# A change to a kernel

A Trainium2 kernel in Tile. Each change is traced through the code before it is run; then its result is given, and at the end why.

## The inputs

From the reference program:

~~~python
D_MODEL = 1024
BATCH = 1
SEQ = 256
DEPTH = 2
EPS = 1e-6
CHUNK = 64
CONV_K = 4
GDN_HEADS = 4
GDN_HEAD_DIM = 128
GDN_DIM = GDN_HEADS * GDN_HEAD_DIM
SSM_HEADS = 8
SSM_HEAD_DIM = 64
SSM_INNER = SSM_HEADS * SSM_HEAD_DIM
SSM_GROUPS = 2
SSM_STATE = 128
SSM_CONV_DIM = SSM_INNER + 2 * SSM_GROUPS * SSM_STATE
MLA_HEADS = 4
MLA_Q_LORA = 512
MLA_KV_LORA = 256
MLA_NOPE = 128
MLA_ROPE = 64
MLA_V = 128
MLA_DIM = MLA_HEADS * MLA_V
ROPE_THETA = 10000.0
Q_BLOCK = 128
N_BRANCH = 3
FFN_DIM = 2816
N_EXPERTS = 8
TOP_K = 2
EXPERT_DIM = 3584
MOE_BLOCK = 256
N_DENSE = (DEPTH + 1) // 2
N_MOE = DEPTH // 2
IN_SPLITS = (
    3 * GDN_DIM,
    GDN_DIM,
    GDN_HEADS,
    GDN_HEADS,
    SSM_INNER,
    SSM_CONV_DIM,
    SSM_HEADS,
    MLA_Q_LORA,
    MLA_KV_LORA,
    MLA_ROPE,
    N_BRANCH * D_MODEL,
)
IN_DIM = sum(IN_SPLITS)
kernel_name = 'hybrid_gdn_ssd_mla_moe_block'
~~~

The reference program's inputs, by name, type and shape:

~~~text
x: float32 [1, 256, 1024]
c: float32 [1, 1024]
positions: int32 [1, 256]
w_ada: float32 [2, 1024, 6144]
b_ada: float32 [2, 6144]
w_in: float32 [2, 1024, 7504]
gdn_conv_w: float32 [2, 4, 1536]
gdn_a_log: float32 [2, 4]
gdn_dt_bias: float32 [2, 4]
gdn_norm_w: float32 [2, 128]
ssm_conv_w: float32 [2, 4, 1024]
ssm_conv_b: float32 [2, 1024]
ssm_a_log: float32 [2, 8]
ssm_dt_bias: float32 [2, 8]
ssm_d: float32 [2, 8]
ssm_norm_w: float32 [2, 512]
mla_q_norm_w: float32 [2, 512]
mla_w_uq: float32 [2, 512, 768]
mla_kv_norm_w: float32 [2, 256]
mla_w_uk: float32 [2, 256, 512]
mla_w_uv: float32 [2, 256, 512]
w_branch_a: float32 [2, 512, 1024]
w_branch_b: float32 [2, 512, 1024]
w_branch_c: float32 [2, 512, 1024]
w_out: float32 [2, 1024, 1024]
ffn_w_gate: float32 [1, 1024, 2816]
ffn_w_up: float32 [1, 1024, 2816]
ffn_w_down: float32 [1, 2816, 1024]
moe_router: float32 [1, 1024, 8]
moe_w_gate: float32 [1, 8, 1024, 3584]
moe_w_up: float32 [1, 8, 1024, 3584]
moe_w_down: float32 [1, 8, 3584, 1024]
final_norm_w: float32 [1024]
~~~

## The kernel

This version passes the check below. Parts that the changes do not touch are left out, as marked.

~~~python
import math
from contextlib import ExitStack
import numpy as np
import concourse.bass as bass
import concourse.tile as tile
from concourse import mybir
from concourse._compat import with_exitstack
F32 = mybir.dt.float32
F32R = mybir.dt.float32r
I32 = mybir.dt.int32
U32 = mybir.dt.uint32
AF = mybir.ActivationFunctionType
OP = mybir.AluOpType
AX = mybir.AxisListType
PSUM = bass.MemoryType.PSUM
P = 128
D = 1024
S = 256
NT = S // P
KD = D // P
DEPTH = 2
FFN = 2816
NE = 8
ED = 3584
EPS = 1e-6
BIG = 1e30
C_ID, C_U, C_MASK, C_MQ, C_FREQ, C_IOTA, C_SU, C_LVL, C_LT0 = 0, 128, 256, 384, 512, 544, 673, 801, 1697
NCST = 1825
PP_GCONV, PP_SCONV, PP_SBIAS, PP_GNW, PP_SNW, PP_QNW, PP_KNW, PP_ALOG, PP_DTB, PP_SD, PP_BADA = (
    0, 48, 80, 88, 89, 93, 97, 99, 111, 123, 127)
NPP = 127 + 48
# ... lines 32 to 50 left out
def trunk_kernel(ctx, tc, a, out, dbg=None):
    nc = tc.nc
    V, A, G, T = nc.vector, nc.scalar, nc.gpsimd, nc.tensor
    dbg = dbg or {}
    cp = ctx.enter_context(tc.tile_pool(name="cp", bufs=1))
    wp = ctx.enter_context(tc.tile_pool(name="wp", bufs=2))
    pp = ctx.enter_context(tc.tile_pool(name="pp", bufs=2, space=PSUM))
    cst = cp.tile([P, NCST], F32, name="cst")
    cT = cp.tile([P, KD], F32, name="cT")
    nc.scalar.dma_start(cT, a["c"])
    nc.scalar.dma_start(cst[:, :C_U], a["consts"][:, :C_U])
    xs = cp.tile([P, NT, D], F32, name="xs")
# ... lines 63 to 65 left out
    for l in range(DEPTH):
        t = cp.tile([P, NPP], F32, name=f"pv{l}")
        nc.scalar.dma_start(t, a["params"][l])
        pv.append(t)
    rt = cp.tile([P, KD, NE], F32, name="rt")
    nc.scalar.dma_start(rt, a["moe_router"][0].rearrange("(k p) n -> p k n", p=P))
    pos = cp.tile([P, NT], I32, name="pos")
# ... lines 73 to 75 left out
    U = cst[:, C_U:C_U + P]
    mask = cst[:, C_MASK:C_MASK + P]
    maskq = cst[:, C_MQ:C_MQ + P]
    ones = cp.tile([P, P], F32, name="ones")
    G.memset(ones, 1.0)
    sc_c = cp.tile([P, KD], F32, name="sc_c")
    A.activation(sc_c, cT, AF.Silu)
    hpool = tc.tile_pool(name="hp", bufs=1)
    hp_ = hpool.__enter__()
    hh = hp_.tile([P, KD, S], F32R, name="hh")
    hl = hp_.tile([P, KD, S], F32R, name="hl")
    def bc(ap, n):
        return ap.unsqueeze(2).to_broadcast([ap.shape[0], ap.shape[1], n])
    def tap(name, ap):
        if name in dbg:
            nc.gpsimd.dma_start(dbg[name], ap)
    def mm(o, l, r, start, stop):
        T.matmul(o, l, r, start=start, stop=stop, skip_group_check=True)
    def mm3(o, lh, ll, rh, rl, start, stop):
        mm(o, lh, rh, start, False)
        mm(o, lh, rl, False, False)
        mm(o, ll, rh, False, stop)
    nsm = [0]
    def small(w, name, dt=F32, bufs=2):
        return cp.tile([P, w], dt, name=name, tag=name, bufs=bufs)
    def rsqrt(y, v, scale, post=1.0):
        n = v.shape[-1]
        d = small(n, f"rsq_d{n}")
        V.tensor_scalar(d, v, scale, EPS, op0=OP.mult, op1=OP.add)
        si = small(n, f"rsq_i{n}", I32)
        V.tensor_scalar(si, d.bitcast(I32), 1, None, op0=OP.arith_shift_right)
# ... lines 107 to 121 left out
    extra = {}
    turn = [0]
    def raw_tile():
        own, more = 3, extra.get("bufs", 0)
        i = turn[0] % (own + more)
        turn[0] += 1
        if i < own:
            return wp.tile([P, 2048], F32, name="raw", tag="raw", bufs=own)
        return extra["pool"].tile([P, 2048], F32, name="raw", tag="rawx", bufs=more)
    ahead = []
    def load_raw(src, k, n, raw=None):
        raw = raw_tile() if raw is None else raw
        nc.sync.dma_start(raw[:, :k * n].rearrange("p (k n) -> p k n", k=k),
                          src.rearrange("(k p) n -> p k n", p=P))
        return raw
    def chunk(src, k, n):
# ... lines 138 to 140 left out
        for k0 in range(0, k, step):
            m = min(step, k - k0) * n
            hi = wp.tile([P, 1024], F32R, name="whi", tag="whi", bufs=3)
            lo = wp.tile([P, 1024], F32R, name="wlo", tag="wlo", bufs=3)
# ... lines 145 to 151 left out
    def mmtile():
        return pp.tile([P, 512], F32, name="mmt", tag="mm", bufs=4)
    def trtile():
        return pp.tile([P, 512], F32, name="trt", tag="sm", bufs=3)
    def smtile():
        return pp.tile([P, 512], F32, name="smt", tag="sm", bufs=3)
    def sstile():
        return pp.tile([P, 512], F32, name="sst", tag="ss", bufs=1)
    modc = [cp.tile([P, 48], F32, name=f"modc{l}") for l in range(DEPTH)]
    def ada_chunk(l, j):
        acc = wp.tile([P, 512], F32, name="acc", tag="acc", bufs=2)
        for half in range(2):
            raw = load_raw(a["w_ada"][l, half * 512:(half + 1) * 512, j * 512:(j + 1) * 512], 4, 512)
            for k in range(4):
                w = raw[:, k * 512:(k + 1) * 512]
                s = sc_c[:, half * 4 + k:half * 4 + k + 1]
                if half == 0 and k == 0:
                    V.tensor_scalar(acc, w, s, None, op0=OP.mult)
                else:
                    V.scalar_tensor_tensor(acc, w, s, acc, op0=OP.mult, op1=OP.add)
        bcol = pv[l][:, PP_BADA + 4 * j:PP_BADA + 4 * j + 4]
        kind = j // 2
        ps = mmtile()
        for b in range(4):
            mm(ps[:, b:b + 1], acc[:, b * P:(b + 1) * P], ones[:, 0:1], True, True)
        m = modc[l][:, 4 * j:4 * j + 4]
        V.scalar_tensor_tensor(m, ps[:, :4], 1.0 if kind in (1, 4) else 0.0, bcol, op0=OP.add, op1=OP.add)
        if kind == 2:
            V.tensor_scalar(m, m, 0.5, None, op0=OP.mult)
    def mod_row(dst, l, kind, c):
        ps = smtile()
        for b in range(4):
            j = kind * 8 + c * 4 + b
            mm(ps[:, b * P:(b + 1) * P], modc[l][:, j:j + 1].to_broadcast([P, P]), ident, True, True)
        A.activation(dst, ps, AF.Copy)
    def transposes(src, nblk, evac, pst=trtile):
        for b0 in range(0, nblk, 2):
            ps = pst()
            nb = min(2, nblk - b0)
            for j in range(nb):
                for t in range(NT):
                    T.transpose(ps[:, j * S + t * P:j * S + (t + 1) * P], src(t, b0 + j), ident)
            for j in range(nb):
                evac(b0 + j, ps[:, j * S:(j + 1) * S])
    def rms_scale(junk):
        ss = small(2 * NT, "ss")
        for c in range(2):
            for t in range(NT):
                A.activation(junk(t, c), xs[:, t, c * 512:(c + 1) * 512], AF.Square,
                             accum_out=ss[:, c * NT + t:c * NT + t + 1])
        V.tensor_add(ss[:, :NT], ss[:, :NT], ss[:, NT:])
        rs = small(NT, "rs")
        rsqrt(rs, ss[:, :NT], 1.0 / D)
        return rs
    def rms_rows(xn):
        rs = rms_scale(lambda t, c: xn[t][c])
        for t in range(NT):
            for c in range(2):
                V.tensor_scalar(xn[t][c], xs[:, t, c * 512:(c + 1) * 512], rs[:, t:t + 1], None, op0=OP.mult)
# ... lines 211 to 215 left out
        def finish(b, tmp):
            A.activation(hh[:, b], tmp, AF.Copy)
            V.tensor_sub(hl[:, b], tmp, hh[:, b].bitcast(F32))
        if between is None:
            def evac(b, ps):
                tmp = wt()
                A.activation(tmp, ps, AF.Identity, scale=col(isc, b), bias=col(ish, b))
                finish(b, tmp)
# ... lines 224 to 232 left out
    cosT = cp.tile([P, NT, 32], F32, name="cosT")
    sinT = cp.tile([P, NT, 32], F32, name="sinT")
    def rope_tables(pool):
        pf = small(NT, "posf")
        V.tensor_copy(pf, pos)
        tmp = lambda name: pool.tile([P, NT, 32], F32, name=name, tag="w2k", bufs=16)
# ... lines 239 to 260 left out
    def softplus(dst, x, n, pool):
        t = lambda nm: pool.tile([P, n], F32, name="sp_" + nm, tag="sp_" + nm, bufs=1)
        ax = t("a")
        V.scalar_tensor_tensor(ax, x, -1.0, x, op0=OP.mult, op1=OP.max)
        V.tensor_scalar(ax, ax, 80.0, None, op0=OP.min)
        e = t("e")
        A.activation(e, ax, AF.Exp, scale=-1.0)
        d = t("d")
        V.tensor_scalar(d, e, 2.0, None, op0=OP.add)
# ... lines 270 to 278 left out
        V.scalar_tensor_tensor(p, p, 1.0, s, op0=OP.add, op1=OP.mult)
        V.tensor_scalar(dst, x, 0.0, None, op0=OP.max)
        V.scalar_tensor_tensor(dst, p, 2.0, dst, op0=OP.mult, op1=OP.add)
    def mixer(l, ada, before=None):
        with tc.tile_pool(name=f"mx{l}", bufs=1, reuse_waits="tile") as mp, \
                tc.tile_pool(name=f"mb{l}", bufs=1, reuse_waits="tile", side="right") as bp, \
                tc.tile_pool(name=f"mc{l}", bufs=1, reuse_waits="tile", side="right") as qp:
            w2n = 16
            def wg(name, dt=F32):
                return mp.tile([P, 512], dt, name=name, tag="w2k", bufs=w2n)
            def wm(name, dt=F32):
                return qp.tile([P, 512], dt, name=name, tag="wm", bufs=9)
            def wz(name, dt=F32):
                return qp.tile([P, 512], dt, name=name, tag="wz", bufs=4)
            def c1(name, dt=F32):
                return bp.tile([P, S], dt, name=name, tag="c1k", bufs=20)
            def cl(name, dt=F32):
                return bp.tile([P, S], dt, name=name, tag="cl", bufs=12)
# ... lines 297 to 299 left out
            def next_ada():
                if ada:
                    ada_chunk(*ada.pop(0))
# ... lines 303 to 331 left out
            def tok_chunk(col0, n, src=None):
                pss = [mmtile(), mmtile()]
                for half in range(2):
                    w = (win if src is None else src)[half * 512:(half + 1) * 512, col0:col0 + n]
                    hi, lo = chunk(w, 4, n)
                    for t in range(NT):
                        for k in range(4):
                            kk = half * 4 + k
                            mm3(pss[t][:, :n], hh[:, kk, t * P:(t + 1) * P], hl[:, kk, t * P:(t + 1) * P], hi[k],
                                lo[k], kk == 0, kk == KD - 1)
                return pss
            h4 = lambda x: x.rearrange("p (h n) -> p h n", h=4)
            yh, yl = {}, {}
            def put_y(br, b, ps, nw):
                yh[br, b] = (cl if br == 2 else c1)("yh", F32R)
                yl[br, b] = (cl if br == 2 else c1)("yl", F32R)
                A.activation(yh[br, b], ps, AF.Copy, scale=nw)
                V.scalar_tensor_tensor(yl[br, b], ps, nw, yh[br, b].bitcast(F32), op0=OP.mult, op1=OP.subtract)
            sz = {}
            def z_chunk(nm, c0):
                pss = tok_chunk(c0, 512)
                for t in range(NT):
                    sz[nm, t] = wz("sz")
                    A.activation(sz[nm, t], pss[t], AF.Silu)
# ... lines 356 to 360 left out
            krr = mp.tile([P, NT, 64], F32, name="krr")
            spx = mp.tile([P, NT, 16], F32, name="spx")
# ... lines 363 to 381 left out
            def put_lat(nm, b, ps, nw):
                th, tl = cl("lh", F32R), cl("ll", F32R)
                lat[nm, b] = (th, tl)
                A.activation(th, ps, AF.Copy, scale=nw)
                V.scalar_tensor_tensor(tl, ps, nw, th.bitcast(F32), op0=OP.mult, op1=OP.subtract)
# ... lines 387 to 428 left out
            def put_rope(b, ps):
                r = cl("ropeT")
                A.activation(r, ps, AF.Copy)
                ropeT.append(r)
# ... lines 433 to 459 left out
            PT = {}
# ... lines 461 to 504 left out
            sp = mp.tile([P, NT * 16], F32, name="sp")
            softplus(sp, spx.rearrange("p t n -> p (t n)"), NT * 16, mp)
            sp3 = sp.rearrange("p (t n) -> p t n", t=NT)
            nega = mp.tile([P, 12], F32, name="nega")
            A.activation(nega, par[:, PP_ALOG:PP_ALOG + 12], AF.Exp)
            gad = mp.tile([P, NT, 12], F32, name="gad")
            for t in range(NT):
                V.scalar_tensor_tensor(gad[:, t], sp3[:, t, :12], -1.0, nega, op0=OP.mult, op1=OP.mult)
            beta = mp.tile([P, NT, 4], F32, name="beta")
# ... lines 514 to 518 left out
            gc = mp.tile([P, 4, 12], F32, name="gc")
            V.tensor_copy(gc, psc[:, :48])
            eg = mp.tile([P, 4], F32, name="eg")
            A.activation(eg, gc[:, 1, :4], AF.Exp)
            neg_eg = mp.tile([P, 4], F32, name="neg_eg")
            V.tensor_scalar(neg_eg, eg, -1.0, None, op0=OP.mult)
            kdd = mp.tile([P, 12], F32, name="kdd")
            V.tensor_sub(kdd, gc[:, 2], gc[:, 0])
            kde = mp.tile([P, 4], F32, name="kde")
            A.activation(kde, kdd[:, :4], AF.Exp)
            def decay(t, c0, n, dst, pst=smtile):
                ps = pst()
                for h in range(n):
                    mm(ps[:, h * P:(h + 1) * P], gad[:, t, c0 + h:c0 + h + 1].to_broadcast([P, P]), U, True, True)
                for h in range(n):
                    V.scalar_tensor_tensor(dst[:, h * P:(h + 1) * P], ps[:, h * P:(h + 1) * P],
                                           gc[:, t, c0 + h:c0 + h + 1], mask, op0=OP.subtract, op1=OP.min)
                A.activation(dst, dst, AF.Exp)
                return ps
# ... lines 538 to 564 left out
            def ssm_x(t):
                ps = sstile()
                for b in range(4):
                    T.transpose(ps[:, b * P:(b + 1) * P], xbc[b][:, t * P:(t + 1) * P], ident)
                Xd.append(wm("X"))
                V.tensor_mul(h8(Xd[t]), h8(ps), bc(sp3[:, t, 4:12], 64))
            def ssm_cb(g):
                ps = sstile()
                for i, (s_, l_) in enumerate(((0, 0), (0, 1), (1, 1))):
                    mm(ps[:, i * P:(i + 1) * P], xbc[4 + g][:, s_ * P:(s_ + 1) * P], xbc[6 + g][:, l_ * P:(l_ + 1) * P],
                       True, True)
                cbs.append(wm("cb"))
                A.activation(cbs[g][:, :384], ps[:, :384], AF.Copy)
            def ssm_m(g, t):
                E = wm("Es")
# ... lines 580 to 622 left out
            def ssm_step():
                if stages:
                    f, *ar = stages.pop(0)
                    f(*ar)
# ... lines 627 to 645 left out
            E = []
# ... lines 647 to 759 left out
            tg = bp.tile([P, NT, 3 * D], F32, name="tg")
# ... lines 761 to 784 left out
            def evac(b, ps):
                A.activation(hh[:, b], ps, AF.Copy)
                V.tensor_sub(hl[:, b], ps, hh[:, b].bitcast(F32))
            transposes(lambda t, b: mg[t][b // 4][:, (b % 4) * P:(b % 4 + 1) * P], KD, evac)
            for c in range(2):
# ... lines 790 to 793 left out
                for t in range(NT):
                    tmp = wg("ot")
                    V.tensor_mul(tmp, pss[t], g1)
                    G.tensor_add(xs[:, t, cs], xs[:, t, cs], tmp)
            tap(f"x1_{l}", xs)
    def dense_ffn(l, ada):
        with tc.tile_pool(name=f"ff{l}", bufs=1, reuse_waits="tile") as fp:
            make_hT(lambda name: fp.tile([P, 512], F32, name=name, tag="w2k", bufs=4),
                    lambda: fp.tile([P, S], F32, name="htmp", tag="cl", bufs=2), l, 3, 4)
            KF = FFN // P
            ah = fp.tile([P, KF, S], F32R, name="ah")
            al = fp.tile([P, KF, S], F32R, name="al")
            for c0 in range(0, FFN, 512):
                n = min(512, FFN - c0)
                res = []
                for nm in ("ffn_w_gate", "ffn_w_up"):
                    pss = [mmtile(), mmtile()]
                    for half in range(2):
                        hi, lo = chunk(a[nm][0, half * 512:(half + 1) * 512, c0:c0 + n], 4, n)
                        for t in range(NT):
                            for k in range(4):
                                kk = half * 4 + k
                                mm3(pss[t][:, :n], hh[:, kk, t * P:(t + 1) * P], hl[:, kk, t * P:(t + 1) * P], hi[k],
                                    lo[k], kk == 0, kk == KD - 1)
                    res.append(pss)
                acts = []
                for t in range(NT):
                    sg = fp.tile([P, 512], F32, name="sg", tag="sg", bufs=4)
                    A.activation(sg[:, :n], res[0][t][:, :n], AF.Silu)
                    V.tensor_mul(sg[:, :n], sg[:, :n], res[1][t][:, :n])
                    acts.append(sg)
                def evac(b, ps):
                    kk = c0 // P + b
                    A.activation(ah[:, kk], ps, AF.Copy)
                    V.tensor_sub(al[:, kk], ps, ah[:, kk].bitcast(F32))
                transposes(lambda t, b: acts[t][:, b * P:(b + 1) * P], n // P, evac)
# ... lines 830 to 832 left out
            for k0 in range(0, KF, 2):
                hi, lo = chunk(a["ffn_w_down"][0, k0 * P:(k0 + 2) * P, :], 2, D)
                for t in range(NT):
                    for k in range(2):
                        kk = k0 + k
                        for c in range(2):
                            cs = slice(c * 512, (c + 1) * 512)
                            mm3(pss[t][c], ah[:, kk, t * P:(t + 1) * P], al[:, kk, t * P:(t + 1) * P], hi[k][:, cs],
                                lo[k][:, cs], kk == 0, kk == KF - 1)
                if ada and k0 % 4 == 2:
                    ada_chunk(*ada.pop(0))
            while ada:
                ada_chunk(*ada.pop(0))
            for c in range(2):
                cs = slice(c * 512, (c + 1) * 512)
                g2 = fp.tile([P, 512], F32, name="g2", tag="g2", bufs=2)
                mod_row(g2, l, 5, c)
                for t in range(NT):
                    tmp = fp.tile([P, 512], F32, name="sg", tag="sg", bufs=4)
                    V.tensor_mul(tmp, pss[t][c], g2)
                    G.tensor_add(xs[:, t, cs], xs[:, t, cs], tmp)
            tap(f"x2_{l}", xs)
    def moe_src(nm, e):
        return a[nm][0, e] if isinstance(e, int) else a[nm][0, bass.ds(e, 1)].rearrange("o k n -> (o k) n")
    def gate_up(e, c):
        return [moe_src(nm, e)[half * 512:(half + 1) * 512, c * 512:(c + 1) * 512]
                for nm in ("moe_w_gate", "moe_w_up") for half in range(2)]
    NSHOT = 5
    def shot(pool, name, dt=F32):
        return pool.tile([P, 2048], dt, name=name, tag="shot", bufs=NSHOT)
    def moe(l):
        with tc.tile_pool(name=f"mw{l}", bufs=1, reuse_waits="tile", side="right") as xp, \
                tc.tile_pool(name=f"mo{l}", bufs=1, reuse_waits="tile") as mp:
            extra.update(pool=xp, bufs=4)
            srcs = [w for c in range(3) for w in gate_up(0, c)]
            ahead.extend(load_raw(w, 4, 512, shot(xp, "raw") if i < NSHOT else None) for i, w in enumerate(srcs))
            h2 = [mp.tile([P, NT, D], F32R, name="h2", tag="h2", bufs=2) for _ in range(2)]
            slot = mp.tile([P, NT, NE], F32, name="slot")
            wsel = mp.tile([P, NT, NE], F32, name="wsel")
            yac = mp.tile([P, NT, D], F32, name="yac")
            ovi = mp.tile([P, 4], I32, name="ovi")
            ovs = mp.tile([P, 3, 2, NT], F32, name="ovs")
            with tc.tile_pool(name=f"mr{l}", bufs=1, reuse_waits="tile") as rp:
                weights = route(l, rp, h2, slot, wsel, ovi, ovs)
                G.memset(yac, 0.0)
                weights()
            with tc.tile_pool(name=f"me{l}", bufs=1, reuse_waits="tile") as ep:
                add = lambda t, cs, ps: V.tensor_add(yac[:, t, cs], yac[:, t, cs], ps)
                pick = lambda e: (lambda t: slot[:, t, e:e + 1], lambda t: wsel[:, t, e:e + 1])
                for e in range(NE - 1):
                    expert(l, e, ep, xp, h2, *pick(e), add)
                overflow(l, ep, xp, h2, add, ovi, ovs)
                rows = {}
                def before_down():
                    g2 = rows["g2"] = mp.tile([P, NT, D], F32, name="g2", tag="h2", bufs=2)
                    for c in range(2):
                        mod_row(g2[:, 0, c * 512:(c + 1) * 512], l, 5, c)
                    nc.scalar.dma_start(g2[:, 1], a["final_w"])
                    for t in range(NT):
                        for c in range(2):
                            cs = slice(c * 512, (c + 1) * 512)
                            G.tensor_mul(yac[:, t, cs], yac[:, t, cs], g2[:, 0, cs])
                            G.tensor_add(xs[:, t, cs], xs[:, t, cs], yac[:, t, cs])
                def add_last(t, cs, ps):
                    V.tensor_mul(yac[:, t, cs], ps, rows["g2"][:, 0, cs])
                    V.tensor_add(xs[:, t, cs], xs[:, t, cs], yac[:, t, cs])
                expert(l, NE - 1, ep, xp, h2, *pick(NE - 1), add_last, before_down)
                o = mp.tile([P, NT, D], F32, name="o", tag="h2", bufs=2)
                rs = rms_scale(lambda t, c: o[:, t, c * 512:(c + 1) * 512])
                for t in range(NT):
                    for c in range(2):
                        cs = slice(c * 512, (c + 1) * 512)
                        V.scalar_tensor_tensor(o[:, t, cs], xs[:, t, cs], rs[:, t:t + 1], rows["g2"][:, 1, cs],
                                               op0=OP.mult, op1=OP.mult)
                        nc.sync.dma_start(out[t * P:(t + 1) * P, cs], o[:, t, cs])
            extra.clear()
    def route(l, rp, h2, slot, wsel, ovi, ovs):
        iota = cst[:, C_IOTA:C_IOTA + P]
        shc = lambda k: modc[l][:, 24 + k:25 + k]
        psb = smtile()
        for k in range(KD):
            mm(psb[:, :NE], shc(k).to_broadcast([P, P]), rt[:, k], k == 0, k == KD - 1)
        base = rp.tile([P, NE], F32, name="base")
        V.tensor_copy(base, psb[:, :NE])
        V.tensor_mul(rt, rt, bc(modc[l][:, 32:40], NE))
        junk = rp.tile([P, 512], F32, name="junk", tag="junk", bufs=2)
        rs = rms_scale(lambda t, c: junk)
        lg = sstile()
        for t in range(NT):
            xT = rp.tile([P, D], F32, name="xT", tag="xT", bufs=2)
            for c in range(2):
                ps = trtile()
                for b in range(4):
                    T.transpose(ps[:, b * P:(b + 1) * P], xs[:, t, (c * 4 + b) * P:(c * 4 + b + 1) * P], ident)
                A.activation(xT[:, c * 512:(c + 1) * 512], ps, AF.Copy)
            for k in range(KD):
                mm(lg[:, t * NE:(t + 1) * NE], xT[:, k * P:(k + 1) * P], rt[:, k], k == 0, k == KD - 1)
        lgs = rp.tile([P, NT, NE], F32, name="lgs")
        for t in range(NT):
            V.scalar_tensor_tensor(lgs[:, t], lg[:, t * NE:(t + 1) * NE], rs[:, t:t + 1], base, op0=OP.mult, op1=OP.add)
        tap("logits", lgs)
        for t in range(NT):
            A.activation(h2[0][:, t], xs[:, t], AF.Copy, scale=rs[:, t:t + 1])
        m8 = rp.tile([P, NT, 8], F32, name="m8")
        i8 = rp.tile([P, NT, 8], U32, name="i8")
# ... lines 938 to 941 left out
        i2 = rp.tile([P, NT, 2], F32, name="i2")
        V.tensor_copy(i2, i8[:, :, :2])
        oh = rp.tile([P, NT, 2, NE], F32, name="oh")
        V.tensor_tensor(oh.rearrange("p t j n -> p (t j) n"), iota[:, :NE].unsqueeze(1).to_broadcast([P, 2 * NT, NE]),
                        bc(i2.rearrange("p t j -> p (t j)"), NE), op=OP.is_equal)
        sel = rp.tile([P, NT, NE], F32, name="sel")
        V.tensor_add(sel, oh[:, :, 0], oh[:, :, 1])
        ps = sstile()
        mm(ps[:, 0:NE], cst[:, C_SU:C_SU + P], sel[:, 0], True, True)
        mm(ps[:, NE:2 * NE], cst[:, C_SU:C_SU + P], sel[:, 1], True, False)
        mm(ps[:, NE:2 * NE], ones, sel[:, 0], False, True)
        V.scalar_tensor_tensor(slot.rearrange("p t n -> p (t n)"), ps[:, :2 * NE], 1.0,
                               sel.rearrange("p t n -> p (t n)"), op0=OP.add, op1=OP.mult)
        def weights():
            for t in range(NT):
                V.scalar_tensor_tensor(h2[1][:, t], xs[:, t], rs[:, t:t + 1], h2[0][:, t].bitcast(F32), op0=OP.mult,
                                       op1=OP.subtract)
            e2 = rp.tile([P, NT], F32, name="e2")
            V.tensor_sub(e2, m8[:, :, 1], m8[:, :, 0])
            A.activation(e2, e2, AF.Exp)
            w = rp.tile([P, 2, NT], F32, name="w")
            V.tensor_scalar(w[:, 0], e2, 1.0, None, op0=OP.add)
            V.reciprocal(w[:, 0], w[:, 0])
            V.tensor_mul(w[:, 1], e2, w[:, 0])
            for t in range(NT):
                V.tensor_scalar(wsel[:, t], oh[:, t, 0], w[:, 0, t:t + 1], None, op0=OP.mult)
                V.scalar_tensor_tensor(wsel[:, t], oh[:, t, 1], w[:, 1, t:t + 1], wsel[:, t], op0=OP.mult, op1=OP.add)
            mm(ps[:, 2 * NE:3 * NE], ones, sel[:, 0], True, False)
            mm(ps[:, 2 * NE:3 * NE], ones, sel[:, 1], False, True)
            over = rp.tile([P, NE], F32, name="over")
            V.tensor_scalar(over, ps[:, 2 * NE:3 * NE], float(P), None, op0=OP.is_gt)
            rank = rp.tile([P, NE], F32, name="rank")
            G.memset(rank[:, 0:1], 0.0)
            for e in range(1, NE):
                G.tensor_add(rank[:, e:e + 1], rank[:, e - 1:e], over[:, e - 1:e])
            ovf = rp.tile([P, 4], F32, name="ovf")
            V.tensor_reduce(ovf[:, 0:1], over, axis=AX.X, op=OP.add)
            tmp8 = rp.tile([P, NE], F32, name="tmp8", tag="tmp8", bufs=2)
            for r in range(3):
                ohr = rp.tile([P, NE], F32, name="ohr", tag="ohr", bufs=2)
                V.scalar_tensor_tensor(ohr, rank, float(r), over, op0=OP.is_equal, op1=OP.mult)
                V.tensor_mul(tmp8, ohr, iota[:, :NE])
                V.tensor_reduce(ovf[:, r + 1:r + 2], tmp8, axis=AX.X, op=OP.add)
                for t in range(NT):
                    V.tensor_mul(tmp8, ohr, slot[:, t])
                    V.tensor_reduce(ovs[:, r, 0, t:t + 1], tmp8, axis=AX.X, op=OP.add)
                    V.tensor_mul(tmp8, ohr, wsel[:, t])
                    V.tensor_reduce(ovs[:, r, 1, t:t + 1], tmp8, axis=AX.X, op=OP.add)
                V.tensor_scalar(ovs[:, r, 0], ovs[:, r, 0], -float(P), None, op0=OP.add)
            V.tensor_copy(ovi, ovf)
        return weights
    def expert(l, e, ep, xp, h2, slot, wsel, add, before_down=None):
        Pm = ep.tile([P, NT, P], F32R, name="Pm", tag="Pm", bufs=2)
        for t in range(NT):
            V.tensor_scalar(Pm[:, t], cst[:, C_IOTA + 1:C_IOTA + P + 1], slot(t), None, op0=OP.is_equal)
        xh = ep.tile([P, KD, P], F32R, name="xh", tag="xh", bufs=2)
        xl = ep.tile([P, KD, P], F32R, name="xl", tag="xl", bufs=2)
        for k0 in range(0, KD, 4):
            ps = trtile()
            for k in range(4):
                for i in range(2):
                    for t in range(NT):
                        mm(ps[:, k * P:(k + 1) * P], h2[i][:, t, (k0 + k) * P:(k0 + k + 1) * P], Pm[:, t],
                           i == 0 and t == 0, i == 1 and t == NT - 1)
            tmp = ep.tile([P, 512], F32, name="sg", tag="sg", bufs=2)
            for k in range(4):
                A.activation(tmp[:, k * P:(k + 1) * P], ps[:, k * P:(k + 1) * P], AF.Identity,
                             scale=modc[l][:, 32 + k0 + k:33 + k0 + k], bias=modc[l][:, 24 + k0 + k:25 + k0 + k])
            fl = lambda x: x[:, k0:k0 + 4].rearrange("p k n -> p (k n)")
            A.activation(fl(xh), tmp, AF.Copy)
            V.tensor_sub(fl(xl), tmp, fl(xh).bitcast(F32))
        pst = trtile()
        for t in range(NT):
            T.transpose(pst[:, t * P:(t + 1) * P], Pm[:, t].bitcast(F32), ident)
        for t in range(NT):
            mm(pst[:, 256:257], Pm[:, t].bitcast(F32), wsel(t), t == 0, t == NT - 1)
        PTm = ep.tile([P, S], F32R, name="PTm", tag="PTm", bufs=2)
        V.tensor_copy(PTm, pst[:, :S])
        ws = small(1, "ws")
        V.tensor_copy(ws, pst[:, 256:257])
        act = []
        for c in range(ED // 512):
            pss = []
            srcs = gate_up(e, c)
            for i in range(2):
                ps = mmtile()
                for half in range(2):
                    hi, lo = chunk(srcs[2 * i + half], 4, 512)
                    for k in range(4):
                        kk = half * 4 + k
                        mm3(ps, xh[:, kk], xl[:, kk], hi[k], lo[k], kk == 0, kk == KD - 1)
                pss.append(ps)
            sg = ep.tile([P, 512], F32, name="sg", tag="sg", bufs=2)
            A.activation(sg, pss[0], AF.Silu)
            V.tensor_mul(sg, sg, pss[1])
            ps = trtile()
            for b in range(4):
                T.transpose(ps[:, b * P:(b + 1) * P], sg[:, b * P:(b + 1) * P], ident)
            if c % 2 == 0:
                two = shot(xp, "act", F32R)
            ah, al = two[:, c % 2 * 1024:c % 2 * 1024 + 512], two[:, c % 2 * 1024 + 512:c % 2 * 1024 + 1024]
            A.activation(ah, ps, AF.Copy)
            V.tensor_sub(al, ps, ah.bitcast(F32))
            act.append((ah, al))
        if before_down is not None:
            before_down()
        pss = [mmtile(), mmtile()]
        KE = ED // P
        for k0 in range(0, KE, 2):
            hi, lo = chunk(moe_src("moe_w_down", e)[k0 * P:(k0 + 2) * P, :], 2, D)
            for k in range(2):
                kk = k0 + k
                ah, al = act[kk // 4]
                bs = slice((kk % 4) * P, (kk % 4 + 1) * P)
                for c in range(2):
                    cs = slice(c * 512, (c + 1) * 512)
                    mm3(pss[c], ah[:, bs], al[:, bs], hi[k][:, cs], lo[k][:, cs], kk == 0, kk == KE - 1)
        for c in range(2):
            cs = slice(c * 512, (c + 1) * 512)
            yh = ep.tile([P, 512], F32R, name="yh", tag="yh", bufs=2)
            yl = ep.tile([P, 512], F32R, name="yl", tag="yl", bufs=2)
            A.activation(yh, pss[c], AF.Copy, scale=ws)
            V.scalar_tensor_tensor(yl, pss[c], ws, yh.bitcast(F32), op0=OP.mult, op1=OP.subtract)
            for t in range(NT):
                ps = smtile()
                mm(ps, PTm[:, t * P:(t + 1) * P], yh, True, False)
                mm(ps, PTm[:, t * P:(t + 1) * P], yl, False, True)
                add(t, cs, ps)
    def overflow(l, ep, xp, h2, add, ovi, ovs):
        n = nc.values_load(ovi[0:1, 0:1], min_val=0, max_val=3)
        with tc.For_i(0, n, 1) as r:
            e = nc.sync.value_load(ovi[0:1, bass.ds(r + 1, 1)], min_val=0, max_val=NE - 1)
            expert(l, e, ep, xp, h2, lambda t: ovs[:, bass.ds(r, 1), 0, t], lambda t: ovs[:, bass.ds(r, 1), 1, t], add)
    def first(pool):
        for j in range(4):
            ada_chunk(0, j)
        rope_tables(pool)
    stop = dbg.get("stop", 9)
    ada = [(0, j) for j in range(4, 12)]
# ... lines 1081 to 1083 left out
    if stop <= 1:
        return hpool.__exit__(None, None, None)
    dense_ffn(0, [(1, j) for j in range(6)])
    if stop <= 2:
        return hpool.__exit__(None, None, None)
    ada = [(1, j) for j in range(6, 12)]
    mixer(1, ada)
    hpool.__exit__(None, None, None)
    if stop <= 3:
        return
    moe(1)
def pack(inputs):
    g = {k: np.asarray(v) for k, v in inputs.items()}
    o = {}
    L = DEPTH
# ... lines 1099 to 1102 left out
    o["params"] = f(np.concatenate([
        taps(g["gdn_conv_w"]), taps(g["ssm_conv_w"]), col(g["ssm_conv_b"]), col(g["gdn_norm_w"]),
        col(g["ssm_norm_w"]), col(g["mla_q_norm_w"]), col(g["mla_kv_norm_w"]),
        rep(g["gdn_a_log"]), rep(g["ssm_a_log"]), rep(g["gdn_dt_bias"]), rep(g["ssm_dt_bias"]), col(np.repeat(g["ssm_d"], 64, axis=1)),
        col(g["b_ada"])], axis=2))
    w = g["w_in"]
    o["w_in"] = f(w)
    o["w_small"] = f(np.concatenate([w[:, :, 4112:4432], w[:, :, 2048:2052], w[:, :, 3592:3600], w[:, :, 2052:2056]],
                                    axis=2))
    uq = g["mla_w_uq"].reshape(L, 512, 4, 192)
    o["w_uq"] = f(np.concatenate([uq[..., :128].reshape(L, 512, 512), uq[..., 128:].reshape(L, 512, 256)], axis=2))
    o["x"] = f(g["x"].reshape(S, D))
    o["c"] = f(g["c"].reshape(KD, P).T)
    o["positions"] = f(g["positions"].reshape(NT, P).T)
    o["final_w"] = f(np.broadcast_to(g["final_norm_w"][None], (P, D)))
    o["consts"] = const_table()
    for n in ("w_ada", "mla_w_uk", "mla_w_uv", "w_branch_a", "w_branch_b", "w_branch_c", "w_out", "ffn_w_gate",
              "ffn_w_up", "ffn_w_down", "moe_router", "moe_w_gate", "moe_w_up", "moe_w_down"):
        o[n] = f(g[n])
    return o
def kernel(**inputs):
    import concourse.bacc as bacc
    from concourse.bass_utils import run_bass_kernel_spmd as run
    nc = bacc.Bacc("TRN2", target_bir_lowering=False, num_devices=1)
    arrays, aps = {}, {}
    for n, v in pack(inputs).items():
        arrays[f"in_{n}_dram"] = v
        aps[n] = nc.dram_tensor(f"in_{n}_dram", v.shape, mybir.dt.from_np(v.dtype), kind="ExternalInput").ap()
    o = nc.dram_tensor("out_0_dram", (S, D), F32, kind="ExternalOutput").ap()
    with tile.TileContext(nc) as tc:
        trunk_kernel(tc, aps, o)
    r = run(nc, [arrays], core_ids=[0])
    return r.results[0]["out_0_dram"].reshape(1, S, D)
~~~

## The check

Each version is built for the chip and then run in the instruction-level simulator with its race detector on. The run must end, and the outputs must be finite and agree with the reference within bounds. A version can fail by a data race, a semaphore race, a deadlock, NaN or inf, wrong values, a read of memory that it has not written, or a refusal by the build. The simulator fills memory that was never written with NaN and refuses most reads of bytes that still belong to an earlier tile. Tile gives a tile its slot at its first write; tiles of one tag take their slots in the order in which the code first writes them, while other ready work may be reordered; a deadlock over slots is found when the kernel is built. The race detector takes semaphore waits and drains, with what follows from them, as order. Queue order serves between TensorE's matmuls and transposes, except in the row-tile case below; on another engine it does not order a compute instruction's write after an earlier compute instruction's read, whatever the distance. It also counts as data races, when nothing orders them, two engines on one PSUM bank and 32-partition quadrant, reads included; two matmuls from different row tiles of one tiling mode into one bank and quadrant; and two Pool instructions in which different Q7 cores both read or both write the same 16 partitions, the cores being counted from each operand's start partition. A wait on an engine's compute instruction covers its earlier compute instructions. Most reads of SBUF or PSUM bytes last written under another tensor's name are refused, padding included.

## Change 1, to the kernel above

~~~diff
--- before.py
+++ after.py
@@ -857,56 +857,59 @@
     def gate_up(e, c):
         return [moe_src(nm, e)[half * 512:(half + 1) * 512, c * 512:(c + 1) * 512]
                 for nm in ("moe_w_gate", "moe_w_up") for half in range(2)]
-    NSHOT = 5
+    NSHOT = 4
     def shot(pool, name, dt=F32):
         return pool.tile([P, 2048], dt, name=name, tag="shot", bufs=NSHOT)
     def moe(l):
         with tc.tile_pool(name=f"mw{l}", bufs=1, reuse_waits="tile", side="right") as xp, \
                 tc.tile_pool(name=f"mo{l}", bufs=1, reuse_waits="tile") as mp:
-            extra.update(pool=xp, bufs=4)
-            srcs = [w for c in range(3) for w in gate_up(0, c)]
+            extra.update(pool=xp, bufs=6)
+            srcs = [w for c in range(4) for w in gate_up(0, c)][:NSHOT + 9]
             ahead.extend(load_raw(w, 4, 512, shot(xp, "raw") if i < NSHOT else None) for i, w in enumerate(srcs))
             h2 = [mp.tile([P, NT, D], F32R, name="h2", tag="h2", bufs=2) for _ in range(2)]
             slot = mp.tile([P, NT, NE], F32, name="slot")
             wsel = mp.tile([P, NT, NE], F32, name="wsel")
-            yac = mp.tile([P, NT, D], F32, name="yac")
+            sel = mp.tile([P, NT, NE], F32, name="sel")
             ovi = mp.tile([P, 4], I32, name="ovi")
             ovs = mp.tile([P, 3, 2, NT], F32, name="ovs")
             with tc.tile_pool(name=f"mr{l}", bufs=1, reuse_waits="tile") as rp:
-                weights = route(l, rp, h2, slot, wsel, ovi, ovs)
-                G.memset(yac, 0.0)
+                weights = route(l, rp, h2, slot, wsel, sel)
+                Pm = choose(mp, lambda t: slot[:, t, 0:1])
                 weights()
             with tc.tile_pool(name=f"me{l}", bufs=1, reuse_waits="tile") as ep:
-                add = lambda t, cs, ps: V.tensor_add(yac[:, t, cs], yac[:, t, cs], ps)
                 pick = lambda e: (lambda t: slot[:, t, e:e + 1], lambda t: wsel[:, t, e:e + 1])
-                for e in range(NE - 1):
-                    expert(l, e, ep, xp, h2, *pick(e), add)
-                overflow(l, ep, xp, h2, add, ovi, ovs)
-                rows = {}
-                def before_down():
-                    g2 = rows["g2"] = mp.tile([P, NT, D], F32, name="g2", tag="h2", bufs=2)
-                    for c in range(2):
-                        mod_row(g2[:, 0, c * 512:(c + 1) * 512], l, 5, c)
-                    nc.scalar.dma_start(g2[:, 1], a["final_w"])
-                    for t in range(NT):
-                        for c in range(2):
-                            cs = slice(c * 512, (c + 1) * 512)
-                            G.tensor_mul(yac[:, t, cs], yac[:, t, cs], g2[:, 0, cs])
-                            G.tensor_add(xs[:, t, cs], xs[:, t, cs], yac[:, t, cs])
-                def add_last(t, cs, ps):
-                    V.tensor_mul(yac[:, t, cs], ps, rows["g2"][:, 0, cs])
-                    V.tensor_add(xs[:, t, cs], xs[:, t, cs], yac[:, t, cs])
-                expert(l, NE - 1, ep, xp, h2, *pick(NE - 1), add_last, before_down)
+                g2 = []
+                def after_first(c):
+                    if c == 0:
+                        for i in range(2):
+                            g2.append(wp.tile([P, 512], F32, name="acc", tag="acc", bufs=2))
+                            mod_row(g2[i], l, 5, i)
+                    if c == 1:
+                        overflow_data(ep, slot, wsel, sel, ovi, ovs)
+                for e in range(NE):
+                    if e:
+                        Pm = choose(mp, lambda t: slot[:, t, e:e + 1])
+                    expert(l, e, ep, xp, h2, Pm, lambda t: wsel[:, t, e:e + 1], g2, after_first if e == 0 else None)
+                fw = mp.tile([P, D], F32, name="fw")
+                nc.sync.dma_start(fw, a["final_w"])
+                overflow(l, mp, ep, xp, h2, g2, ovi, ovs)
                 o = mp.tile([P, NT, D], F32, name="o", tag="h2", bufs=2)
+                f = mp.tile([P, NT, D], F32, name="f", tag="h2", bufs=2)
                 rs = rms_scale(lambda t, c: o[:, t, c * 512:(c + 1) * 512])
                 for t in range(NT):
                     for c in range(2):
                         cs = slice(c * 512, (c + 1) * 512)
-                        V.scalar_tensor_tensor(o[:, t, cs], xs[:, t, cs], rs[:, t:t + 1], rows["g2"][:, 1, cs],
-                                               op0=OP.mult, op1=OP.mult)
+                        G.tensor_mul(f[:, t, cs], xs[:, t, cs], fw[:, cs])
+                for t in range(NT):
+                    for c in range(2):
+                        cs = slice(c * 512, (c + 1) * 512)
+                        if c:
+                            V.tensor_scalar(o[:, t, cs], f[:, t, cs], rs[:, t:t + 1], None, op0=OP.mult)
+                        else:
+                            A.activation(o[:, t, cs], f[:, t, cs], AF.Copy, scale=rs[:, t:t + 1])
                         nc.sync.dma_start(out[t * P:(t + 1) * P, cs], o[:, t, cs])
             extra.clear()
-    def route(l, rp, h2, slot, wsel, ovi, ovs):
+    def route(l, rp, h2, slot, wsel, sel):
         iota = cst[:, C_IOTA:C_IOTA + P]
         shc = lambda k: modc[l][:, 24 + k:25 + k]
         psb = smtile()
@@ -944,7 +947,6 @@
         oh = rp.tile([P, NT, 2, NE], F32, name="oh")
         V.tensor_tensor(oh.rearrange("p t j n -> p (t j) n"), iota[:, :NE].unsqueeze(1).to_broadcast([P, 2 * NT, NE]),
                         bc(i2.rearrange("p t j -> p (t j)"), NE), op=OP.is_equal)
-        sel = rp.tile([P, NT, NE], F32, name="sel")
         V.tensor_add(sel, oh[:, :, 0], oh[:, :, 1])
         ps = sstile()
         mm(ps[:, 0:NE], cst[:, C_SU:C_SU + P], sel[:, 0], True, True)
@@ -952,10 +954,10 @@
         mm(ps[:, NE:2 * NE], ones, sel[:, 0], False, True)
         V.scalar_tensor_tensor(slot.rearrange("p t n -> p (t n)"), ps[:, :2 * NE], 1.0,
                                sel.rearrange("p t n -> p (t n)"), op0=OP.add, op1=OP.mult)
+        for t in range(NT):
+            V.scalar_tensor_tensor(h2[1][:, t], xs[:, t], rs[:, t:t + 1], h2[0][:, t].bitcast(F32), op0=OP.mult,
+                                   op1=OP.subtract)
         def weights():
-            for t in range(NT):
-                V.scalar_tensor_tensor(h2[1][:, t], xs[:, t], rs[:, t:t + 1], h2[0][:, t].bitcast(F32), op0=OP.mult,
-                                       op1=OP.subtract)
             e2 = rp.tile([P, NT], F32, name="e2")
             V.tensor_sub(e2, m8[:, :, 1], m8[:, :, 0])
             A.activation(e2, e2, AF.Exp)
@@ -966,34 +968,39 @@
             for t in range(NT):
                 V.tensor_scalar(wsel[:, t], oh[:, t, 0], w[:, 0, t:t + 1], None, op0=OP.mult)
                 V.scalar_tensor_tensor(wsel[:, t], oh[:, t, 1], w[:, 1, t:t + 1], wsel[:, t], op0=OP.mult, op1=OP.add)
-            mm(ps[:, 2 * NE:3 * NE], ones, sel[:, 0], True, False)
-            mm(ps[:, 2 * NE:3 * NE], ones, sel[:, 1], False, True)
-            over = rp.tile([P, NE], F32, name="over")
-            V.tensor_scalar(over, ps[:, 2 * NE:3 * NE], float(P), None, op0=OP.is_gt)
-            rank = rp.tile([P, NE], F32, name="rank")
-            G.memset(rank[:, 0:1], 0.0)
-            for e in range(1, NE):
-                G.tensor_add(rank[:, e:e + 1], rank[:, e - 1:e], over[:, e - 1:e])
-            ovf = rp.tile([P, 4], F32, name="ovf")
-            V.tensor_reduce(ovf[:, 0:1], over, axis=AX.X, op=OP.add)
-            tmp8 = rp.tile([P, NE], F32, name="tmp8", tag="tmp8", bufs=2)
-            for r in range(3):
-                ohr = rp.tile([P, NE], F32, name="ohr", tag="ohr", bufs=2)
-                V.scalar_tensor_tensor(ohr, rank, float(r), over, op0=OP.is_equal, op1=OP.mult)
-                V.tensor_mul(tmp8, ohr, iota[:, :NE])
-                V.tensor_reduce(ovf[:, r + 1:r + 2], tmp8, axis=AX.X, op=OP.add)
-                for t in range(NT):
-                    V.tensor_mul(tmp8, ohr, slot[:, t])
-                    V.tensor_reduce(ovs[:, r, 0, t:t + 1], tmp8, axis=AX.X, op=OP.add)
-                    V.tensor_mul(tmp8, ohr, wsel[:, t])
-                    V.tensor_reduce(ovs[:, r, 1, t:t + 1], tmp8, axis=AX.X, op=OP.add)
-                V.tensor_scalar(ovs[:, r, 0], ovs[:, r, 0], -float(P), None, op0=OP.add)
-            V.tensor_copy(ovi, ovf)
         return weights
-    def expert(l, e, ep, xp, h2, slot, wsel, add, before_down=None):
-        Pm = ep.tile([P, NT, P], F32R, name="Pm", tag="Pm", bufs=2)
+    def overflow_data(rp, slot, wsel, sel, ovi, ovs):
+        iota = cst[:, C_IOTA:C_IOTA + P]
+        ps = sstile()
+        mm(ps[:, :NE], ones, sel[:, 0], True, False)
+        mm(ps[:, :NE], ones, sel[:, 1], False, True)
+        over = rp.tile([P, NE], F32, name="over")
+        V.tensor_scalar(over, ps[:, :NE], float(P), None, op0=OP.is_gt)
+        rank = rp.tile([P, NE], F32, name="rank")
+        G.memset(rank[:, 0:1], 0.0)
+        for e in range(1, NE):
+            G.tensor_add(rank[:, e:e + 1], rank[:, e - 1:e], over[:, e - 1:e])
+        ovf = rp.tile([P, 4], F32, name="ovf")
+        V.tensor_reduce(ovf[:, 0:1], over, axis=AX.X, op=OP.add)
+        tmp8 = rp.tile([P, NE], F32, name="tmp8", tag="tmp8", bufs=2)
+        for r in range(3):
+            ohr = rp.tile([P, NE], F32, name="ohr", tag="ohr", bufs=2)
+            V.scalar_tensor_tensor(ohr, rank, float(r), over, op0=OP.is_equal, op1=OP.mult)
+            V.tensor_mul(tmp8, ohr, iota[:, :NE])
+            V.tensor_reduce(ovf[:, r + 1:r + 2], tmp8, axis=AX.X, op=OP.add)
+            for t in range(NT):
+                V.tensor_mul(tmp8, ohr, slot[:, t])
+                V.tensor_reduce(ovs[:, r, 0, t:t + 1], tmp8, axis=AX.X, op=OP.add)
+                V.tensor_mul(tmp8, ohr, wsel[:, t])
+                V.tensor_reduce(ovs[:, r, 1, t:t + 1], tmp8, axis=AX.X, op=OP.add)
+            V.tensor_scalar(ovs[:, r, 0], ovs[:, r, 0], -float(P), None, op0=OP.add)
+        V.tensor_copy(ovi, ovf)
+    def choose(mp, slot):
+        Pm = mp.tile([P, NT, P], F32R, name="Pm", tag="Pm", bufs=2)
         for t in range(NT):
             V.tensor_scalar(Pm[:, t], cst[:, C_IOTA + 1:C_IOTA + P + 1], slot(t), None, op0=OP.is_equal)
+        return Pm
+    def expert(l, e, ep, xp, h2, Pm, wsel, g2, after=None):
         xh = ep.tile([P, KD, P], F32R, name="xh", tag="xh", bufs=2)
         xl = ep.tile([P, KD, P], F32R, name="xl", tag="xl", bufs=2)
         for k0 in range(0, KD, 4):
@@ -1043,8 +1050,8 @@
             A.activation(ah, ps, AF.Copy)
             V.tensor_sub(al, ps, ah.bitcast(F32))
             act.append((ah, al))
-        if before_down is not None:
-            before_down()
+            if after is not None:
+                after(c)
         pss = [mmtile(), mmtile()]
         KE = ED // P
         for k0 in range(0, KE, 2):
@@ -1058,20 +1065,23 @@
                     mm3(pss[c], ah[:, bs], al[:, bs], hi[k][:, cs], lo[k][:, cs], kk == 0, kk == KE - 1)
         for c in range(2):
             cs = slice(c * 512, (c + 1) * 512)
+            y = ep.tile([P, 512], F32, name="sg", tag="sg", bufs=2)
+            V.scalar_tensor_tensor(y, pss[c], ws, g2[c], op0=OP.mult, op1=OP.mult)
             yh = ep.tile([P, 512], F32R, name="yh", tag="yh", bufs=2)
             yl = ep.tile([P, 512], F32R, name="yl", tag="yl", bufs=2)
-            A.activation(yh, pss[c], AF.Copy, scale=ws)
-            V.scalar_tensor_tensor(yl, pss[c], ws, yh.bitcast(F32), op0=OP.mult, op1=OP.subtract)
+            A.activation(yh, y, AF.Copy)
+            V.tensor_sub(yl, y, yh.bitcast(F32))
             for t in range(NT):
                 ps = smtile()
                 mm(ps, PTm[:, t * P:(t + 1) * P], yh, True, False)
                 mm(ps, PTm[:, t * P:(t + 1) * P], yl, False, True)
-                add(t, cs, ps)
-    def overflow(l, ep, xp, h2, add, ovi, ovs):
+                V.tensor_add(xs[:, t, cs], xs[:, t, cs], ps)
+    def overflow(l, mp, ep, xp, h2, g2, ovi, ovs):
         n = nc.values_load(ovi[0:1, 0:1], min_val=0, max_val=3)
         with tc.For_i(0, n, 1) as r:
             e = nc.sync.value_load(ovi[0:1, bass.ds(r + 1, 1)], min_val=0, max_val=NE - 1)
-            expert(l, e, ep, xp, h2, lambda t: ovs[:, bass.ds(r, 1), 0, t], lambda t: ovs[:, bass.ds(r, 1), 1, t], add)
+            Pm = choose(mp, lambda t: ovs[:, bass.ds(r, 1), 0, t])
+            expert(l, e, ep, xp, h2, Pm, lambda t: ovs[:, bass.ds(r, 1), 1, t], g2)
     def first(pool):
         for j in range(4):
             ada_chunk(0, j)
~~~

### Trace

1. The hunks, in order.
- H1: `NSHOT` 5→4 (tag `shot`, pool `xp`); `rawx` bufs 4→6; prefetch list becomes 13 sources; `yac` removed, `sel` moves to `mp`; first `Pm` built by `choose(mp, ...)`; `g2` becomes two `acc` tiles from `wp`, written inside expert 0; all 8 experts run, then `overflow`; new tiles `fw`, `f` (tag `h2`); final scale split over G, A, V.
- H2: `sel` allocation leaves `route`.
- H3: the `h2[1]` write moves ahead of `weights`.
- H4: overflow bookkeeping moves to `overflow_data` (pool `ep`, own `ss` PSUM tile); `choose` added; `Pm` tag now in `mp`.
- H5: `before_down` replaced by `after(c)` inside the c loop.
- H6: new `y` (tag `sg`) carries `ws` and `g2[c]`; scatter adds straight into `xs`; `overflow` calls `choose`.

2. Prefetch count. `range(4)` × 4 sources = 16, cut to `NSHOT + 9` = 13. Indices 0–3 take the 4 `shot` slots. Indices 4–12 call `raw_tile` 9 times with `i = turn % 9`; nine consecutive turns cover every residue, so 3 `raw` and 6 `rawx` tiles, equal to their bufs. `chunk` is partly left out; how it consumes `ahead` is not visible. The printed order matches: expert 0 requests `srcs[2*i+half]` for c=0,1,2 (12 sources) and then c=3's first, which is index 12.

3. Can `shot` deadlock with 4 slots? `ED // 512` = 7, and `two` is allocated at c=0,2,4,6: 4 tiles, all live until the down loop reads `act[kk // 4]` for kk=0..27. In expert 0 the four shot raws are all sources of c=0, and the first `two` is written after both c=0 PSUM groups, which depend on those four chunks. All four slots are then releasable. Expert e+1's first `two` waits for a tile of expert e whose readers are e's down matmuls; these need only `raw`, `rawx`, `whi`, `wlo` and `mm` slots, none held by a finished requirement of e+1 that e's down loop waits on in tag order, since e's tiles are written first. Four live tiles fit four slots exactly.

4. SBUF space. The totals of `cp`, `wp` are partly unseen, so only differences are formed, per partition. `xp`: old 5×8192 + 4×8192 = 73728; new 4×8192 + 6×8192 = 81920, +8192. `mp`: −8192 (`yac`), +64 (`sel`), +2048 (`Pm`, 2×1024), +4096 (`fw`) = −1984. `ep`: −2048 (`Pm`), plus `over`, `rank`, `ovf` at 32 and 2×32 each for `tmp8`, `ohr` = +224. Expert phase: 8192 − 1984 − 1824 = +4384 bytes. Route phase: 8192 − 1984 − about 288 = about +5920 bytes. Growth exists in both phases; the headroom cannot be read from the printed lines, so this stays an open risk and not a finding.

5. `g2` in tag `acc`, bufs 2. Earlier `acc` tiles belong to `ada_chunk`; the last calls are in `mixer(1, ada)`, and `moe` calls none. Both tiles are written by `A.activation(dst, ps, AF.Copy)` in `mod_row` at expert 0, c=0, and first read in expert 0's output loop. Both stay live through `overflow` and no third `acc` tile is requested. `mod_row(g2[i], l, 5, i)` reads `modc[1]` columns 40–47, written by `ada_chunk` j=10,11. Its `smtile` competes for 3 `sm` slots with `pst` and the transpose tile, both of which have readers that do not depend on `g2`.

6. Is `xs` overwritten before `route` finishes with it? The reads are `rms_scale`, the transposes, `h2[0]` and `V.scalar_tensor_tensor(h2[1][:, t], xs[:, t], ...)`. All are traced before the first `V.tensor_add(xs[:, t, cs], xs[:, t, cs], ps)`, and that add depends on matmuls reading both `h2` tiles. Later experts gather from `h2[i]`, not `xs`, so updating `xs` per expert leaves their inputs intact.

7. Arithmetic. Old: xs += g2 · Σ scatter(ws·down). New: `y = (pss[c]·ws)·g2[c]`; `g2[c]` holds the same row on every partition (broadcast `modc` column against `ident`), so scaling in slot layout equals scaling in token layout. Empty slots have zero `Pm` columns, `ws` = 0, finite `pss`, zero `PTm` rows. The end: `f = xs·fw`, `o = f·rs`, the same product as before. `y` has one PSUM tensor input and one SBUF input plus an SBUF pointer scalar at partition 0; the Trainium skill page "PSUM — Partial Sum Buffer" allows a VectorE instruction one PSUM tensor input. `pss[c]` now has VectorE as its only reader.

8. `sg` slots, bufs 2. In the output loop `y` (c=0), `y` (c=1) follow the last `sg` (c=6), whose transposes precede the down loop. Each `y` is freed by `yh` and `yl`. The next expert's `tmp` follows in tag order, and the chain contains no backward wait.

9. `choose` and `Pm`. The lambda over `e` is called inside `choose` and `expert` during the same trip, so late binding is harmless. `slot` is written in `route` before the first `choose`; `wsel` by `weights()` before expert 0. At most two `Pm` tiles overlap, and the loop body allocates one more after expert 7's is finished.

10. `overflow_data`. `sel` lives in `mp`, written by `V.tensor_add(sel, oh[:, :, 0], oh[:, :, 1])`, so it survives the close of `rp`. The single `ss` slot was last held by `route`'s `ps`, released after the `slot` write. One group, start on the first matmul, columns 0–7. `rank` is built by GpSimd on partition-aligned columns, each core on its own 16 partitions. `ovi`, `ovs` are written at expert 0, c=1, long before `values_load`. Overflow of expert 7 uses slot − 128 and is independent of order.

11. Tail. `fw` is [128, 1024] and `final_w` is broadcast to (P, D): shapes agree. `o` and `f` take the two `h2` slots, whose last readers are inside the `For_i`; both are first written after it, `o` by the `Square` junk writes, `f` by `G.tensor_mul`, all SBUF operands. Each `f[:, t, cs]` is written for t=0,1, c=0,1 before being read. `o` is rewritten by A (c=0) or V (c=1) after `rs`, which depends on every junk write through `ss`. The output DMA reads the slice just written. With n=0 the loop is skipped and nothing afterwards reads its tiles.

12. Weighing. No certain fault was found. The possible ones, ranked: a build refusal for space from the unresolved 4–6 KiB growth, then a slot deadlock through the unseen part of `chunk`. The riskiest new access is the in-place `V.tensor_add(xs[:, t, cs], ...)`, closed by the `h2[1]` write in `route`, which feeds it through the gather matmuls. The forecast is that this version passes.

Verdict before the run: it passes the check (chance of passing: 66 in 100).

### Result

The version passed the check.

## Why change 1 passed

A near version deadlocked:

~~~text
DeadlockException: Deadlock detected!
Tile raw_17549 (needed by I-17398, BassTileLoopBlock from kernel.py::1080) is waiting for a slot of tag 'rawx' of pool 'mw1' (bufs=6); only 1 of that tag's slots is held (by raw_17382), but this control-flow block can't start until as many are free as its body uses.
If the tiles on a line above must be live at the same time, raise bufs= for their tag or give some of them another tag.
  line 1141, in kernel: with tile.TileContext(nc) as tc:
~~~

From that version to this one:

~~~diff
--- before.py
+++ after.py
@@ -891,5 +891,6 @@
                         Pm = choose(mp, lambda t: slot[:, t, e:e + 1])
                     expert(l, e, ep, xp, h2, Pm, lambda t: wsel[:, t, e:e + 1], g2, after_first if e == 0 else None)
-                fw = load_raw(a["final_w"], 1, D)
+                fw = mp.tile([P, D], F32, name="fw")
+                nc.sync.dma_start(fw, a["final_w"])
                 overflow(l, mp, ep, xp, h2, g2, ovi, ovs)
                 o = mp.tile([P, NT, D], F32, name="o", tag="h2", bufs=2)
~~~

The tightest place is the prefetch ring meeting the `For_i` block. `own + more` is 3 + 6 = 9 slots. Each expert streams 7×4 gate/up sources and 28/2 = 14 down sources, 42 in all, one `chunk` call each; `chunk` is partly left out, but if each call takes one `raw_tile`, the loop body runs round the ring more than four times and uses all 6 `rawx` slots. The deciding rule comes from the message: a control-flow block cannot start until as many slots of a tag are free as its body uses.

The near version had `fw = load_raw(a["final_w"], 1, D)` ahead of `overflow`. That takes a ring tile named `raw`, and `fw` is read only after the loop, by `G.tensor_mul(f[:, t, cs], xs[:, t, cs], fw[:, cs])`. One slot is then held across the block, leaving 5 of 6. The message reports one `rawx` slot held, by `raw_17382`, likely `fw`, while `raw_17549` waits. The block waits for the slot, and the slot's release waits for the block.

`fw = mp.tile([P, D], F32, name="fw")` keeps it right: its own tile in `mp`, outside the ring. Of the other tags that the body cycles, `shot`, `Pm` and `sg` hold nothing with a reader after the loop, and `g2` sits in `acc`, which `expert` does not allocate from in the printed lines.

On a chip. No chip run of this version is shown, and a pass in the simulator leaves that open.

The trace in hindsight. No single step decided it: steps 2, 3, 5, 8 and 9 counted slots correctly, and step 5, for `g2`, asked which tiles stay live across `For_i`, but none asked how many slots of a tag must be free before the block can start. Step 11 checked `fw` for shape alone and missed that its separate allocation protects `rawx`.

Step 9, "called inside `choose` and `expert` during the same trip", holds. Step 6 also holds for the printed lines: its list of the reads of `xs` is complete there, and only the few lines of `route` that are left out could not be checked.

Steps 2 and 3 rested on the left-out part of `chunk`. The pass settles both doubts of step 12 for this build: the growth of 4384 bytes and about 5920 bytes fits, and no slot deadlock arises.

To carry over. When a change allocates and fills a tile before a `tc.For_i` block whose body does not use it, and reads it after the block in an instruction that waits for the block, check its tag: if the body uses all bufs of that tag, as a rotating load ring does, the held slot stops the block from starting.
